# A change to a kernel

A Trainium2 kernel in raw Bass. Each change is traced through the code before it is run; then its result is given, and at the end why.

## The inputs

From the reference program:

~~~python
D_MODEL = 1024
BATCH = 1
SEQ = 1024
DEPTH = 1
D_MIX = D_MODEL
SSM_WIDTH = D_MIX // 2
SSM_GROUP = 16
SSM_GROUPS = SSM_WIDTH // SSM_GROUP
SSM_STATE = 64
MLA_HEADS = 4
QK_NOPE = 128
QK_ROPE = 64
QK_DIM = QK_NOPE + QK_ROPE
V_HEAD = 128
MLA_WIDTH = MLA_HEADS * V_HEAD
Q_LORA = 256
KV_LORA = 128
PLE_DIM = 256
ROPE_THETA = 10000.0
Q_BLOCK = 128
LN_EPS = 1e-5
RMS_EPS = 1e-6
DT_MIN = 1e-3
DT_MAX = 1e-1
MAX_POS_OFFSET = 4096
DEEPNORM_ALPHA = (2 * DEPTH) ** 0.25
DEEPNORM_BETA = (8 * DEPTH) ** -0.25
IN_SPLITS = (SSM_WIDTH, SSM_WIDTH, Q_LORA, KV_LORA, QK_ROPE, MLA_WIDTH)
D_IN = sum(IN_SPLITS)
IN_SPLIT_POINTS = tuple(int(v) for v in np.cumsum(IN_SPLITS)[:-1])
GRID_W = 64
HEAD_DIM = 64
N_HEADS_DIL = 8
N_HEADS_NA = 8
WIDTH_DIL = N_HEADS_DIL * HEAD_DIM
WIDTH_NA = N_HEADS_NA * HEAD_DIM
DIL_PATTERNS = ((128, 1), (512, 4), (2048, 16))
QUERY_BLOCK = 64
NA_ROWS_MAX = 8
NA_COLS = 16
T5_BUCKETS = 32
T5_MAX_DISTANCE = 1024
D_FF = 2816
CONV_WIDTH = 3
def setup_inputs(seed=0):
    out = dict(first_inputs(seed))
    for name, value in second_inputs(seed + 1).items():
        if name != "x":
            out[name + "_2"] = value
    return out
def setup_inputs(seed=0):
    import zlib
    import numpy as np
    out = dict(_drawn_inputs(seed))
    spreads = {}
    factors = {'a_re': 64.0,
     'a_im': 64.0,
     'log_dt': 64.0,
     'b_re': 64.0,
     'b_im': 64.0,
     'c_re': 64.0,
     'c_im': 64.0,
     'b_glu': 8.0,
     'q_norm_g': 8.0,
     'kv_norm_g': 8.0,
     'g_mix_2': 8.0,
     'g_ffn_2': 3.758,
     'conv_b_2': 8.0,
     'g_final_2': 2.704}
    for name, (base, spread) in spreads.items():
        noise = np.random.default_rng([zlib.crc32(name.encode()), seed]).standard_normal(out[name].shape)
        drawn = base * np.exp(spread * noise) if base else spread * noise
        out[name] = __import__('jax').numpy.asarray(drawn.astype(out[name].dtype))
    for name, factor in factors.items():
        out[name] = (out[name] * factor).astype(out[name].dtype)
    return out
~~~

## The kernel

This version passes the check below. Parts that the changes do not touch are left out, as marked.

~~~python
import math
from contextlib import ExitStack
import numpy as np
import concourse.bass as bass
from concourse import mybir
F32 = mybir.dt.float32
I32 = mybir.dt.int32
F32R = mybir.dt.float32r
ALU = mybir.AluOpType
ACT = mybir.ActivationFunctionType
P = 128
SEQ = 1024
D = 1024
FT = D // P
BANK = 512
PAGE = 1024
RING = 4
PAGES, FRONT = 50, 12
LN_EPS, RMS_EPS = 1e-5, 1e-6
ALPHA = 2.0 ** 0.25
MASKED = -1e30
GROUPS, GC, STATE = 32, 16, 64
PAIRS = GROUPS // 2
STEP = P // GC
CHUNKS = SEQ // STEP
MLA_HEADS = 4
MLA_SCALE = (128 + 64) ** -0.5
HEADS2, HD = 8, 64
N_UP = 22
# ... lines 30 to 35 left out
VEC = {}
# ... lines 37 to 43 left out
def program(nc, t, out):
    with ExitStack() as ctx:
        sems = {}
        def S(name):
            if name not in sems:
                sems[name] = ctx.enter_context(nc.semaphore(name))
            return sems[name]
        front = ctx.enter_context(nc.sbuf_tensor("front", [P, FRONT * PAGE], F32))
        back = ctx.enter_context(nc.sbuf_tensor("back", [P, (PAGES - FRONT) * PAGE], F32))
        pages_at = nc.sbuf_base - PAGES * PAGE * 4
        def cols(a, b, parts=P):
            if b <= FRONT * PAGE:
# ... lines 56 to 63 stand in the diff
        def page(a, n=1, off=0):
            return cols(a * PAGE + off, (a + n) * PAGE + off)
        def pages(a, n):
            return page(a, n).rearrange("p (k t) -> p k t", k=n)
        def two(b):
            return ps[:, b:b + 2, :].rearrange("p a b -> p (a b)")
        vec = sb("vec", N_VEC)
        ident = sb("ident", P)
        ones = sb("ones", P)
        rope_c = sb("rope_c", 2)
# ... lines 74 to 77 left out
        small = sb("small", 24 * PAIRS)
        ptab = sb("ptab", 2 * PAIRS * 9)
        dsk = sb("dsk", GROUPS)
# ... lines 81 to 91 left out
        XN = pages(4, FT)
# ... lines 93 to 95 left out
        GS = pages(16, 4)
# ... lines 97 to 101 left out
        GM = pages(24, 4)
# ... lines 103 to 106 left out
        TM = page(36, 4).rearrange("p (g n) -> p g n", g=GROUPS)
# ... lines 108 to 112 left out
        KB = cols(_bc + 1024, _bc + 1024 + 512).rearrange("p (i q c) -> p i q c", i=2, q=PAIRS)
        QN, QR, KN = pages(28, 4), pages(32, 4), pages(36, 4)
        VT = pages(40, 4).rearrange("p k (a d) -> p (k a) d", a=2)
# ... lines 116 to 122 stand in the diff
        x_dram = nc.dram_tensor("ssm_in_by_feature", (512, SEQ), F32, kind="Internal").ap()
# ... lines 124 to 126 left out
        OAT = pages(28, 4)
# ... lines 128 to 135 stand in the diff
        _pt = 36 * PAGE
        NPT = [[cols(_pt + 768 * k + 384 * i, _pt + 768 * k + 384 * (i + 1)) for i in range(2)] for k in range(2)]
        NB = cols(38 * PAGE, 41 * PAGE).rearrange("p (b i v r c) -> p b i v r c", b=2, i=2, v=2, r=16)
# ... lines 139 to 144 left out
        HV, HV2 = pages(24, FT), pages(20, FT)
# ... lines 146 to 151 stand in the diff
        relb, gains, zero = sb("relb", 8), sb("gains", 16), sb("zero", 1)
# ... lines 153 to 158 left out
        def one(view, m):
            return view[:, m:m + 1] if isinstance(m, int) else view[:, bass.ds(m, 1)]
# ... lines 161 to 166 stand in the diff
            return slice((k % 2) * BANK + k // 2 * P, (k % 2) * BANK + k // 2 * P + P)
# ... lines 168 to 315 left out
        def two_ranges(a, step):
# ... lines 317 to 323 stand in the diff
                    hp, b = divmod(u, 8)
                    first = dl_window(b)[0]
# ... lines 326 to 331 left out
                    for r in range(4):
                        for i in range(2):
                            h = slice(64 * i, 64 * i + 64)
                            at = b * P + 32 * r
# ... lines 336 to 340 left out
                if 0 <= t < DL_UNITS:
                    pe.wait_ge(S("dil_norm"), t + 1)
                    for i in range(2):
                        if t >= 1:
                            pe.wait_ge(S("dil_pt_dve" if i else "dil_pt_act"), t)
                        for j in range(4):
                            at = BANK * i + j * P
# ... lines 348 to 350 left out
                if 0 <= o < DL_UNITS:
# ... lines 352 to 357 left out
                    for j in range(2):
                        for i in range(2):
                            at = (2 * hp + i) * HD
# ... lines 361 to 363 left out
                    if o % 4 == 3:
                        for r in range(4):
                            for j in range(2):
# ... lines 367 to 373 stand in the diff
                                                   start=False, stop=r == 3 and j == 1, skip_group_check=True)
                    mm.then_inc(S("dil_out"), 1)
        def dl_dve(dve):
            for u in range(DL_UNITS + DL_OUT):
                if u < DL_UNITS:
# ... lines 379 to 384 left out
                    for i in range(2):
                        k = 2 * (u % 4) + i
                        near = dl_window(b)[2]
# ... lines 388 to 391 left out
                t = u - DL_TURN
# ... lines 393 to 399 stand in the diff
                    k = 2 * (u % 4)
                    dve.wait_ge(S("dil_exp"), 2 * u + 2)
                    dve.reciprocal(na_inv[:, k:k + 2], na_sum[:, k:k + 2]).then_inc(S("dil_inv"), 1)
        def dl_act(act):
            for u in range(DL_UNITS + DL_OUT):
# ... lines 405 to 411 left out
                t = u - DL_TURN
# ... lines 413 to 419 stand in the diff
                if o >= 0 and o % 4 == 3:
                    hp, half = divmod(o // 4, 2)
                    act.wait_ge(S("dil_out"), o + 1)
# ... lines 423 to 430 stand in the diff
                    x = DSC[u % 3][:, BANK * i:BANK * (i + 1)]
                    ins = pool.tensor_scalar(x, x, na_inv[:, k:k + 1], 1.0, ALU.mult, ALU.mult)
                ins.then_inc(S("dil_norm"), 1)
        def na_unit(u):
            hp, m = divmod(u, 8)
            first = max(m - 1, 0)
# ... lines 437 to 573 left out
        def norm_pe(pe, N, kts, src, ones_, centered, T, ready=None, parts=FT):
# ... lines 575 to 605 left out
        def norm_act(act, N, kts, src, dst, gain, bias, epscol, centered, T, then=None):
# ... lines 607 to 647 left out
        B_WOUT = 39
        B_WPG = B_WOUT + 16
        B_V1 = B_WPG + 16
        B_QK1 = B_V1 + 4
        B_V2 = B_QK1 + 16
        B_QK2 = B_V2 + 4
        B_MERGE = B_QK2 + 16
# ... lines 655 to 665 stand in the diff
                sp.dma_start(ring[:, b % RING, 0:cols], src).then_inc(S(f"w_landed{b % RING}"), 16)
            def loads(base, first, srcs):
                for j, (src, cols) in enumerate(srcs):
                    if not (isinstance(first, int) and first + j < RING):
                        sp.wait_ge(S("w_used"), first + (j - RING + 1))
                    load(base + j, None, src, cols)
            def tile_of(w, m):
                return (w[bass.ds(m, 1)].rearrange("a p n -> (a p) n"), w.shape[2])
# ... lines 674 to 679 left out
            with sp.Fori(1, 4) as i:
                loads(0, i * 8, w_in_blocks(i))
            loads(B_UKV, B_UKV, [tile_of(t["w_ukv"], 0)])
# ... lines 683 to 717 stand in the diff
                    at, a = (2 * hp + i) * 1024, DTAB[hp % 2] + 864 * i
                    sp.dma_start(cols(a, a + 384), bass.AP(dist_dram.tensor, at, [[1, 4], [4, 32], [1, 384]]))\
                        .then_inc(S(f"dist_table{hp % 2}"), 16)
                    sp.dma_start(cols(a + 384, a + 864), bass.AP(dist_dram.tensor, at + 512, [[0, 4], [1, 32], [1, 480]]))\
                        .then_inc(S(f"dist_table{hp % 2}"), 16)
# ... lines 723 to 734 stand in the diff
            for hp in range(4):
                if hp >= 2:
                    sp.wait_ge(S("na_scores_read"), 16 * (hp - 1))
                for i in range(2):
                    for r in range(16):
                        first = min(max(r - 4, 0), 8)
# ... lines 741 to 750 left out
            for k in range(FT):
                sp.wait_ge(S("norm_ready"), tiles_to("final", k + 1))
                sp.dma_start(out[k * P:(k + 1) * P, :], X4[:, k, :]).then_inc(S("out_written"), 16)
            sp.wait_ge(S("out_written"), 16 * FT)
        ADA_BLOCKS = [2 * i + 1 for i in range(16)] + [B_WOUT + 2 * i + 1 for i in range(16)] + \
# ... lines 756 to 762 stand in the diff
                b = ADA_BLOCKS[a]
                x = ring[:, b % RING, :]
                pool.wait_ge(S(f"w_landed{b % RING}"), 16 * (b // RING + 1))
                rows = x.rearrange("p (k n) -> p k n", k=FT)
                pool.tensor_tensor(rows, rows, csilu[:].unsqueeze(2).to_broadcast((P, FT, P)), ALU.mult)\
                    .then_inc(S("ada_step"), 1)
                for s, w in enumerate((512, 256)):
                    pool.wait_ge(S("ada_step"), 3 * a + s + 1)
# ... lines 771 to 781 stand in the diff
                    .then_inc(S("tm_landed"), 16)
# ... lines 783 to 794 left out
            for s in range(STEP):
                pool.dma_start(y_dram.rearrange("(g c) t -> c g t", c=GC)[:, :, s * CHUNKS:(s + 1) * CHUNKS],
                               UU[s * GC:(s + 1) * GC, :, :]).then_inc(S("y_in_dram"), 16)
# ... lines 798 to 801 left out
            pool.wait_ge(S("norm_ready"), tiles_to("q_norm", 2))
# ... lines 803 to 825 stand in the diff
                if its > 1:
                    with pool.Fori(1, its) as i:
# ... lines 828 to 854 stand in the diff
# ... lines 855 to 862 left out
        def _(act):
            for h in range(4):
# ... lines 865 to 879 stand in the diff
# ... lines 880 to 892 left out
            def ada_read(a0, n):
                act.wait_ge(S("ada_done"), ADA_STAGES.index((a0, n)) + 1)
# ... lines 895 to 937 left out
            for m in range(4):
                act.wait_ge(S("kv_tile"), m + 1)
                act.activation(KN[:, m, :], two(2 * (m % 2)), ACT.Copy).then_inc(S("kv_free"), 1)
            for kt in range(8):
                act.wait_ge(S("kv_tile"), 4 + kt + 1)
                act.activation(VT[:, kt, :], ps[:, kt % 4, :], ACT.Copy).then_inc(S("kv_free"), 1)
            for m in range(4):
                act.wait_ge(S("q_tile"), m + 1)
                act.activation(QN[:, m, :], two(2 * (m % 2)), ACT.Copy).then_inc(S("q_free"), 1)
            for k in range(4):
                act.activation(YF[:, k, :], YF[:, k, :], ACT.Gelu_apprx_tanh).then_inc(S("yg_ready"), 1)
            for m in range(4):
                act.wait_ge(S("glu_tile"), m + 1)
                if m >= 2:
                    act.wait_ge(S("glu_used"), m - 1)
                act.activation(page(20 + m % 2), two(2 * (m % 2)), ACT.Sigmoid, bias=V("b_glu", m))\
# ... lines 954 to 968 stand in the diff
            def high(k, ready, count, src):
                act.wait_ge(S(ready), count)
                act.activation(HH[k], src[:, k, :], ACT.Copy).then_inc(S("h_high"), 1)
            act.wait_ge(S("gains_made"), 1)
            act.wait_ge(S("norm_ready"), tiles_to("ln_1", FT))
            act.dma_start(x_spill, X2).then_inc(S("x2_spilled"), 16)
# ... lines 975 to 981 stand in the diff
            every4 = page(22)[0:HEADS2, 512:1024]
            act.activation(near[:, 191:256], ps[0:HEADS2, 5, 447:512], ACT.Copy).then_inc(S("dist_free"), 1)
            act.activation(near[:, 256:320], ps[0:HEADS2, 6, 0:64], ACT.Copy).then_inc(S("dist_free"), 1)
            act.activation(every4.rearrange("p (b x) -> p b x", b=4)[:, 0], far[:, 0], ACT.Copy).then_inc(S("dist_free"), 1)
            act.activation(every4[:, 128:239], far[:, 1, 0:111], ACT.Copy).then_inc(S("dist_free"), 1)
            act.activation(every4[:, 272:384], far[:, 2, 16:128], ACT.Copy).then_inc(S("dist_free"), 1)
            act.activation(every4[:, 384:512], far[:, 3], ACT.Copy).then_inc(S("dist_free"), 1)
            act.wait_ge(S("dist_free"), 6)
            act.dma_start(dist_dram, page(22)[0:HEADS2, :]).then_inc(S("dist_in_dram"), 16)
# ... lines 991 to 1071 left out
        def _(dve):
# ... lines 1073 to 1077 left out
            def tt(o, a, b, op):
                link(dve.tensor_tensor(o, a, b, op))
# ... lines 1080 to 1098 left out
            link(dve.memset(ones_kv[:], 1.0 / 128))
# ... lines 1100 to 1106 stand in the diff
            reduce_angle(sm(5), sm(9))
# ... lines 1108 to 1141 left out
            kre, kim = (sm(x).unsqueeze(2).to_broadcast((P, PAIRS, 8)) for x in (11, 12))
# ... lines 1143 to 1149 stand in the diff
                return x.unsqueeze(2).to_broadcast((P, PAIRS, n, GC))
# ... lines 1151 to 1184 left out
            while m < CHUNKS:
                t1 = page(28, 1).rearrange("p (q n) -> p q n", q=PAIRS)[:, :, 0:m]
                t2 = page(29, 1).rearrange("p (q n) -> p q n", q=PAIRS)[:, :, 0:m]
                cmul(EE[:, 0, :, m:2 * m], EE[:, 1, :, m:2 * m], EE[:, 0, :, 0:m], EE[:, 1, :, 0:m],
                     sm(8).unsqueeze(2).to_broadcast((P, PAIRS, m)),
                     sm(7).unsqueeze(2).to_broadcast((P, PAIRS, m)), t1, t2)
                cmul(sm(8), sm(7), sm(8), sm(7), sm(8), sm(7), sm(9), sm(10))
# ... lines 1192 to 1199 stand in the diff
            tt(GSB[0:GC, :, 0:GC], GSB[0:GC, :, 0:GC], dg, ALU.add)
# ... lines 1201 to 1217 left out
            dve.wait_ge(S("scanned"), 2 * PAIRS)
# ... lines 1219 to 1227 left out
            dve.sem_inc(S("dve_step"), 1)
# ... lines 1229 to 1235 stand in the diff
            dve.wait_ge(S("act_step"), ACT_STEP["rope_sin"])
            link(dve.tensor_scalar(SIN, SIN, rope_c[:, 1:2], None, ALU.mult))
# ... lines 1238 to 1245 left out
            dve.wait_ge(S("kr_landed"), 64)
# ... lines 1247 to 1260 left out
            for m in range(4):
                dve.wait_ge(S("glu_sig"), m + 1)
                tt(page(20 + m % 2), page(20 + m % 2), YF[:, m, :], ALU.mult)
                link(dve.tensor_tensor(GS[:, m, :].rearrange("p (n s) -> p s n", s=STEP),
                                       GS[:, m, :].rearrange("p (n s) -> p s n", s=STEP),
                                       page(20 + m % 2).rearrange("p (s n) -> p s n", s=STEP), ALU.mult))
# ... lines 1267 to 1284 stand in the diff
                        if m > 1:
# ... lines 1286 to 1294 left out
            def low(base, src):
                for k in range(FT):
                    dve.wait_ge(S("h_high"), base + k + 1)
                    dve.tensor_tensor(HL[k], src(k), HH[k].bitcast(F32), ALU.subtract)\
                        .then_inc(S("h_split"), 1)
# ... lines 1300 to 1380 left out
        def _(pe):
            def block_landed(b, q=None):
                pe.wait_ge(S(f"w_landed{b % RING}"), 16 * (b // RING + 1) if q is None else q * 16 + 16)
            def tile(bank, slot, rhs, kts=FT, at=0, start=True, stop=True, k0=0, step=P, give_back=False, ready=None,
                     between=None):
                for k in range(kts):
# ... lines 1387 to 1390 left out
                    for nt in range(2):
# ... lines 1392 to 1394 left out
                        if give_back and k == 0 and nt == 0:
                            mm.then_inc(S("w_used"), 1)
                return mm
            def ada_column(a, back):
                pe.wait_ge(S("ada_summed"), a + 1)
                a0, n = [x for x in ADA_STAGES if x[0] <= a][-1]
                if a == a0 and a > 0:
                    pe.wait_ge(S("ada_read"), ADA_STAGES.index((a0, n)))
                pe.matmul(ps[:, 4, a - a0:a - a0 + 1], ring[:, ADA_BLOCKS[a] % RING, 0:P], ones[:, 0:1],
                          start=True, stop=True).then_inc(S(back), 1)
            def ada_last(a, back, half_back):
                pe.wait_ge(S("ada_summed"), a + 1)
                n = [x for x in ADA_STAGES if x[0] <= a][-1][1]
                x, o = ring[:, ADA_BLOCKS[a] % RING, 0:P], ps[:, 4, n - 1:n]
                pe.matmul(o[0:64, :], x[:, 0:64], ones[:, 0:1], start=True, stop=True).then_inc(S(half_back), 1)
# ... lines 1410 to 1415 stand in the diff
                    block_landed(b)
                    if m >= 2:
                        pe.wait_ge(S(free), m - 1)
                    tile(2 * (m % 2), b % RING, rhs, ready=ready if m == 0 else None, give_back=m > 0,
                         between=(lambda: ada_column(a0 + m - 1, "w_used")) if m else None).then_inc(S(done), 1)
# ... lines 1421 to 1424 left out
            xn = lambda k: XN[:, k, :]
# ... lines 1426 to 1432 stand in the diff
                for j in range(4):
# ... lines 1434 to 1495 left out
            pe.sem_inc(S("w_used"), 1)
# ... lines 1497 to 1505 left out
            pe.sem_inc(S("w_used"), 1)
# ... lines 1507 to 1515 left out
            pe.sem_inc(S("w_used"), 1)
            pe.wait_ge(S("yg_ready"), 4)
            pe.wait_ge(S("qr_free"), 2)
            for m in range(4):
# ... lines 1520 to 1522 left out
                mm = tile(2 * (m % 2), (B_GLU + m // 2) % RING, lambda k: YF[:, k, :], kts=4,
                          at=(m % 2) * P, step=2 * P)
                mm.then_inc(S("glu_tile"), 1)
                if m % 2:
                    pe.wait_ge(S("glu_tile"), m + 1)
                    pe.sem_inc(S("w_used"), 1)
# ... lines 1529 to 1531 left out
            pe.wait_ge(S("mla_scores_read"), 32 + MLA_HEADS)
            pe.wait_ge(S("p_landed"), 16)
            for m in range(8):
                block_landed(B_PP + m // 4)
                if m >= 2:
                    pe.wait_ge(S("pp_free"), m - 1)
                mm = tile(2 * (m % 2), (B_PP + m // 4) % RING, lambda k: PT_IN[:, k, :], kts=2,
                          at=(m % 4) * P, step=BANK)
                mm.then_inc(S("pp_tile"), 1)
                if m % 4 == 3:
# ... lines 1542 to 1553 stand in the diff
            norm_pe(pe, "rms_mix", FT, None, ones[:], False, TEMPS_3)
# ... lines 1555 to 1557 left out
            for x in range(4):
                mm = pe.matmul(ps[0:HEADS2, 4 + x, :], relb[0:33, :], page(20, 2)[0:33, x * BANK:(x + 1) * BANK],
# ... lines 1560 to 1579 stand in the diff
                else:
                    bank = 5 + s % 3
                    if s < 8:
                        src = lambda j: DVT[:, j, :].rearrange("p (i x r) -> p r i x", i=2, r=4)[:, s // 2, s % 2, :]
                    else:
                        first = P * (s - 7) - 64 if s < 15 else (0, 1, 6, 7)[s - 15] * P
# ... lines 1586 to 1589 left out
            def qk_tiles(A, base, a0):
                sets, banks = (8, 2) if A == "na" else (19, 3)
                for m in range(8):
# ... lines 1593 to 1598 left out
                    tile3(2 * (m % 2), n % 2, "w_used" if m else None,
                          between=(lambda: ada_column(a0 + m - 1, "raw_used")) if m else None)\
# ... lines 1601 to 1629 left out
                pe.sem_inc(S("w_used"), 1)
# ... lines 1631 to 1666 left out
            pe.sem_inc(S("raw_used"), 1)
# ... lines 1668 to 1677 left out
                    tile3(2 * (j % 2), n % 2, None if start else "w_used", FT if start else None)\
# ... lines 1679 to 1683 left out
            pe.sem_inc(S("w_used"), 1)
# ... lines 1685 to 1695 left out
                        tile3(4 * j + 2 * half, n % 2, None if start else "w_used", 2 * FT if start else None)\
# ... lines 1697 to 1701 left out
            pe.sem_inc(S("w_used"), 1)
# ... lines 1703 to 1729 left out
    def cols(v):
        return v.reshape(-1, P).T
# ... lines 1732 to 1761 left out
        "w_ada": tiled(g["w_ada_2"][0]), "w_glu": tiled(g["w_glu"][0], 2 * P),
        "w_uq": tiled(_np.concatenate([uq_plain, uq_rot, halves(uq_rot)], axis=1), 512),
        "w_ukv": tiled(ukv, 1024), "w_pp": tiled(g["w_pp"][0], 512),
        "w_out": tiled(g["w_out"][0]), "w_pg": tiled(g["w_pg"][0]),
# ... lines 1766 to 1790 left out
        "w_qk_dil": tiled(_np.concatenate([dq, dk], axis=1)), "w_v_dil": by_two(dv),
        "w_qk_na": tiled(_np.concatenate([nq, nk], axis=1)), "w_v_na": by_two(nv),
# ... lines 1793 to 1809 left out
~~~

## The check

Each version is built for the chip and then run in the instruction-level simulator with its race detector on. The run must end, and the outputs must be finite and agree with the reference within bounds. A version can fail by a data race, a semaphore race, a deadlock, NaN or inf, wrong values, a read of memory that it has not written, or a refusal by the build. The simulator fills memory that was never written with NaN and refuses most reads of bytes that still belong to an earlier tile.

## Change 1, to the kernel above

~~~diff
--- before.py
+++ after.py
@@ -56,8 +56,8 @@
                 return front[0:parts, a:b]
             return back[0:parts, a - FRONT * PAGE:b - FRONT * PAGE]
         def rounded_pages(name, a, n):
-            return [nc.alloc_sbuf_tensor_at(f"{name}_{k}", [P, PAGE], F32R,
-                                            offset=pages_at + (a + k) * PAGE * 4)[:, :] for k in range(n)]
+            return [nc.alloc_sbuf_tensor_at(f"{name}_{k}", [P, PAGE], F32R, offset=pages_at + at * PAGE * 4)[:, :]
+                    for k, at in enumerate(range(a, a + n) if isinstance(a, int) else a)]
         ps = ctx.enter_context(nc.psum_tensor("ps", [P, 8, BANK], F32))
         def sb(name, cols, dt=F32):
             return ctx.enter_context(nc.sbuf_tensor(f"sb_{name}", [P, cols], dt))
@@ -116,7 +116,7 @@
         KROT, CM = page(44), page(45)
         COS, SIN = page(48), page(49)
         OBUF = [page(12 + i).rearrange("p (k d) -> p k d", k=8) for i in range(2)]
-        PP, PT_IN = pages(28, FT), pages(36, 2)
+        PP, PT_IN = pages(28, FT), pages(20, 2)
         X2, X2_SUM = pages(42, FT), page(15)
         def sm(x):
             return small[:, x * PAIRS:(x + 1) * PAIRS]
@@ -128,8 +128,8 @@
         DQ, DK, DVT = pages(28, 4), pages(24, 4), pages(38, 4)
         DV = cols(12 * PAGE, 12 * PAGE + 19 * BANK).rearrange("p (s d) -> p s d", s=19)
         DTAB = [32 * PAGE, 12 * PAGE + 19 * BANK]
-        DSC = [page(34 + k) for k in range(3)]
-        DPT, DPC = 37 * PAGE, 38 * PAGE
+        DSC = [page(35), page(37), page(38)]
+        DPT, DPC = 39 * PAGE, 40 * PAGE
         QN2, ONT = pages(12, 4), pages(16, 4)
         NSC = [cols(32 * PAGE + 768 * k, 32 * PAGE + 768 * (k + 1)) for k in range(2)]
         NP = [cols(32 * PAGE + 768 * k, 32 * PAGE + 768 * (k + 1)) for k in range(2, 5)]
@@ -146,6 +146,11 @@
         X3, X4 = pages(12, FT), pages(4, FT)
         HH, HL = rounded_pages("h_high", 4, FT), rounded_pages("h_low", 42, FT)
         WR = rounded_pages("w_parts", 34, 4)
+        WR_1 = rounded_pages("w_parts_1", 36, 4)
+        MH, ML = rounded_pages("mix_high", (15, 46, 48, 49, 42, 43, 44, 45), 8), \
+            rounded_pages("mix_low", (16, 17, 18, 19, 24, 25, 26, 27), 8)
+        UH, UL = rounded_pages("u_high", (12, 13, 14, 20, 21, 22, 23, 40), 8), \
+            rounded_pages("u_low", (16, 17, 18, 19, 24, 25, 26, 27), 8)
         AR = rounded_pages("ffn_parts", 38, 4)
         x_spill = nc.dram_tensor("residual", (D, SEQ), F32, kind="Internal").ap()\
             .rearrange("(k p) t -> p k t", p=P)
@@ -161,6 +166,7 @@
         DVE_STEP = {n: i + 1 for i, n in enumerate((
             "dt_are", "theta_reduced", "w_table", "cp_table", "tables_built", "g_skip", "states_ready",
             "angle_reduced", "cm_zero", "rotary_ready"))}
+        POOL_STEP = {"tm_zero": 1, "zero": 2, "relb_ones": 7, "dist_masked": 8}
         ACT_STEP = {"c_ready": 1, "dt_ready": 2, "mag_ready": 3, "sin_ready": 5, "rope_sin": 7}
         block = ctx.enter_context(nc.Block())
         def turned_at(k):
@@ -317,7 +323,7 @@
             return cols(a, a + 2 * step).rearrange("p (i s) -> p i s", i=2)[:, :, 0:256]
         def dl_turned(u, i):
             near = DPT + 512 * (u % 2) + 256 * i
-            return two_ranges(near, DPC + 512 * (u % 8) + 256 * i - near)
+            return two_ranges(near, DPC + 512 * (u % 4) + 256 * i - near)
         def dl_pe(pe):
             for u in range(DL_UNITS + DL_OUT):
                 if u < DL_UNITS:
@@ -367,7 +373,7 @@
                                 for i in range(2):
                                     at = (2 * hp + i) * HD
                                     y = ps[64 * i:64 * i + 64, 6 + g % 2, :].rearrange("p (b q) -> p b q", b=4)
-                                    x = cols(DPC + 2048 * (g % 2), DPC + 2048 * (g % 2) + 2048)\
+                                    x = cols(DPC, DPC + 2048)\
                                         .rearrange("p (b i q) -> p i b q", b=4, i=2)
                                     q = slice(P * j + 32 * r, P * j + 32 * r + 32)
                                     mm = pe.matmul(y[:, :, 32 * r:32 * r + 32], DV[:, 2 * r + j, at:at + HD], x[:, i, :, q],
@@ -393,7 +399,7 @@
                 if 0 <= t < DL_UNITS:
                     dve.wait_ge(S("dil_turned"), 2 * t + 2)
                     if t >= 2:
-                        dve.wait_ge(S("dil_out"), t - 1)
+                        dve.wait_ge(S("dil_out"), t if t % 4 == 0 else t - 1)
                     dve.tensor_copy(dl_turned(t, 1), ps[:, 5, :].rearrange("p (i s) -> p i s", i=2))\
                         .then_inc(S("dil_pt_dve"), 1)
                 if u < DL_UNITS:
@@ -413,7 +419,7 @@
                 if 0 <= t < DL_UNITS:
                     act.wait_ge(S("dil_turned"), 2 * t + 1)
                     if t >= 2:
-                        act.wait_ge(S("dil_out"), t - 1)
+                        act.wait_ge(S("dil_out"), t if t % 4 == 0 else t - 1)
                     act.activation(dl_turned(t, 0), ps[:, 4, :].rearrange("p (i s) -> p i s", i=2), ACT.Copy)\
                         .then_inc(S("dil_pt_act"), 1)
                 o = u - DL_OUT
@@ -423,8 +429,10 @@
                     act.activation(OAT[:, hp, BANK * half:BANK * (half + 1)].rearrange("p (b j r) -> p b r j", b=4, r=4),
                                    ps[:, 6 + o // 4 % 2, :].rearrange("p (b r j) -> p b r j", b=4, r=4),
                                    ACT.Copy).then_inc(S("dil_out_read"), 1)
-        def dl_pool(pool):
+        def dl_pool(pool, then):
             for u in range(DL_UNITS):
+                if u == 8:
+                    then()
                 pool.wait_ge(S("dil_inv"), u + 1)
                 for i in range(2):
                     k = 2 * (u % 4) + i
@@ -655,11 +663,11 @@
         B_WOUT2 = B_MERGE + 24
         B_UP = B_WOUT2 + 8
         B_DOWN = B_UP + 2 * N_UP
-        KINDS = (["split"] * 4 + ["split", "raw"] * 8) * 2 + \
+        KINDS = ["split", "raw"] * 16 + (["split"] * 4 + ["split", "raw"] * 8) * 2 + \
             ["split", "split", "raw"] * 8 + ["split"] * (8 + 2 * N_UP + N_UP)
-        assert len(KINDS) == B_DOWN + N_UP - B_V1
+        assert len(KINDS) == B_DOWN + N_UP - B_WOUT
         def nth(b):
-            return KINDS[:b - B_V1].count(KINDS[b - B_V1])
+            return KINDS[:b - B_WOUT].count(KINDS[b - B_WOUT])
         @block.sync
         def _(sp):
             def load(b, q, src, cols=PAGE):
@@ -683,35 +691,29 @@
             loads(B_UQ, B_UQ, [tile_of(t["w_uq"], m) for m in range(2)])
             loads(B_GLU, B_GLU, [tile_of(t["w_glu"], m) for m in range(2)])
             loads(B_PP, B_PP, [tile_of(t["w_pp"], m) for m in range(2)])
-            def with_ada(base, w, m0, ada0, its):
-                with sp.Fori(0, its) as i:
-                    blocks_ = []
-                    for j in range(4):
-                        blocks_ += [tile_of(w, i * 4 + (m0 + j)), tile_of(t["w_ada"], i * 4 + (ada0 + j))]
-                    loads(base, i * 8 + base, blocks_)
-            with_ada(B_WOUT, t["w_out"], 0, 16, 2)
-            with_ada(B_WPG, t["w_pg"], 0, 24, 2)
             def slot_free(b):
                 o = b - RING
-                if o < B_V1:
+                if o < B_WOUT:
                     return "w_used", o + 1
-                return ("w_split" if KINDS[o - B_V1] == "split" else "raw_used"), nth(o) + 1
+                return ("w_split" if KINDS[o - B_WOUT] == "split" else "raw_used"), nth(o) + 1
             def stage(b0, per, its, srcs):
                 for j, (src, cols) in enumerate(srcs(0)):
                     name, count = slot_free(b0 + j)
                     sp.wait_ge(S(name), count)
                     load(b0 + j, None, src, cols)
                 if its > 1:
-                    kinds = KINDS[b0 - B_V1:b0 - B_V1 + per]
+                    kinds = KINDS[b0 - B_WOUT:b0 - B_WOUT + per]
                     more = {"w_split": kinds.count("split"), "raw_used": kinds.count("raw")}
                     with sp.Fori(1, its) as i:
                         for j, (src, cols) in enumerate(srcs(i)):
                             name, count = slot_free(b0 + per + j)
                             sp.wait_ge(S(name), i * more[name] + (count - more[name]))
                             load(b0 + j, None, src, cols)
-            def qk_blocks(w, ada0):
+            def ada_blocks(w, ada0):
                 return lambda i: [x for j in range(4) for x in (tile_of(w, i * 4 + j),
                                                                 tile_of(t["w_ada"], i * 4 + (ada0 + j)))]
+            stage(B_WOUT, 8, 2, ada_blocks(t["w_out"], 16))
+            stage(B_WPG, 8, 2, ada_blocks(t["w_pg"], 24))
             stage(B_V1, 4, 1, lambda i: [tile_of(t["w_v_dil"], b) for b in range(4)])
             def dist_tables(hp):
                 for i in range(2):
@@ -723,12 +725,12 @@
             sp.wait_ge(S("dist_in_dram"), 16)
             dist_tables(0)
             dist_tables(1)
-            stage(B_QK1, 8, 2, qk_blocks(t["w_qk_dil"], 32))
+            stage(B_QK1, 8, 2, ada_blocks(t["w_qk_dil"], 32))
             stage(B_V2, 4, 1, lambda i: [tile_of(t["w_v_na"], b) for b in range(4)])
             for hp in range(2, 4):
                 sp.wait_ge(S("dil_scores_read"), 16 * (hp - 1))
                 dist_tables(hp)
-            stage(B_QK2, 8, 2, qk_blocks(t["w_qk_na"], 40))
+            stage(B_QK2, 8, 2, ada_blocks(t["w_qk_na"], 40))
             sp.wait_ge(S("na_bias_empty"), 4)
             sp.dma_start(COLM, bass.AP(t["na_masks"].tensor, 8 * 704 + 40, [[0, 16], [704, 8], [1, 24]]))\
                 .then_inc(S("colm_landed"), 16)
@@ -756,7 +758,7 @@
             [b0 + 2 * i + 1 for b0 in (B_QK1, B_QK2) for i in range(8)]
         ADA_STAGES = [(0, 16), (16, 8), (24, 8), (32, 8), (40, 8)]
         def ada_given(a):
-            return ADA_BLOCKS[a] + 1 if a < 32 else a - 31
+            return ADA_BLOCKS[a] + 1 if a < 16 else a - 15
         @block.gpsimd
         def _(pool):
             def ada_sum(a):
@@ -771,11 +773,11 @@
                     pool.tensor_tensor(x[:, 0:w], x[:, 0:w], x[:, w:2 * w], ALU.add).then_inc(S("ada_step"), 1)
                 pool.wait_ge(S("ada_step"), 3 * a + 3)
                 pool.tensor_tensor(x[:, 0:P], x[:, 0:P], x[:, P:2 * P], ALU.add).then_inc(S("ada_summed"), 1)
-            pool.memset(TM, 0.0).then_inc(S("tm_zero"), 1)
+            pool.memset(TM, 0.0).then_inc(S("pool_step"), 1)
             pool.wait_ge(S("act_step"), ACT_STEP["c_ready"])
             for a in range(8):
                 ada_sum(a)
-            pool.wait_ge(S("tm_zero"), 1)
+            pool.wait_ge(S("pool_step"), POOL_STEP["tm_zero"])
             pool.wait_ge(S("dve_step"), DVE_STEP["g_skip"])
             for s in range(STEP):
                 pool.dma_start(TM[s * GC:(s + 1) * GC, :, s * GC:P], GSB[0:GC, :, 0:P - s * GC])\
@@ -803,23 +805,32 @@
             for half in range(2):
                 pool.dma_start(page(46)[64 * half:64 * half + 64, :], KR[0:64, :]).then_inc(S("kr_landed"), 16)
                 pool.dma_start(page(47)[64 * half:64 * half + 64, :], KR[64:128, :]).then_inc(S("kr_landed"), 16)
+            pool.memset(zero[:], 0.0).then_inc(S("pool_step"), 1)
+            pool.wait_ge(S("pool_step"), POOL_STEP["zero"])
+            pool.wait_ge(S("glu_used"), 4)
+            for k in range(4):
+                pool.tensor_tensor(MH[k], GS[:, k, :], zero[:, 0:1].to_broadcast((P, PAGE)), ALU.add)\
+                    .then_inc(S("pool_step"), 1)
+                pool.wait_ge(S("pool_step"), POOL_STEP["zero"] + k + 1)
+                pool.tensor_tensor(ML[k], GS[:, k, :], MH[k].bitcast(F32), ALU.subtract).then_inc(S("gs_split"), 1)
             pool.wait_ge(S("mla_out"), 32)
             pool.dma_start(PT_IN, t["pT"].rearrange("(k p) t -> p k t", p=P)).then_inc(S("p_landed"), 16)
             def split(b, i=0, per=0):
-                n, more = nth(b), KINDS[b - B_V1:b - B_V1 + per].count("split")
+                n, more = nth(b), KINDS[b - B_WOUT:b - B_WOUT + per].count("split")
                 pool.wait_ge(S(f"w_landed{b % RING}"), i * (16 * per // RING) + 16 * (b // RING + 1))
                 if (n >= 2 or per) and b < B_DOWN + 2:
-                    pool.wait_ge(S("w_used"), i * more + (B_V1 + n - 1))
+                    pool.wait_ge(S("w_used"), i * more + (B_WOUT + n - 1))
                 elif b >= B_DOWN + 2:
                     pool.wait_ge(S("down_used"), 2 * (b - B_DOWN) - 2)
                 raw = ring[:, b % RING, :]
-                pool.tensor_tensor(WR[n % 2], raw, zero[:, 0:1].to_broadcast((P, PAGE)), ALU.add)\
+                parts = WR_1 if b < B_V1 else WR
+                pool.tensor_tensor(parts[n % 2], raw, zero[:, 0:1].to_broadcast((P, PAGE)), ALU.add)\
                     .then_inc(S("w_high"), 1)
                 pool.wait_ge(S("w_high"), i * more + (n + 1))
-                pool.tensor_tensor(WR[2 + n % 2], raw, WR[n % 2].bitcast(F32),
+                pool.tensor_tensor(parts[2 + n % 2], raw, parts[n % 2].bitcast(F32),
                                    ALU.subtract).then_inc(S("w_split"), 1)
             def split_stage(b0, per, its):
-                kinds = KINDS[b0 - B_V1:b0 - B_V1 + per]
+                kinds = KINDS[b0 - B_WOUT:b0 - B_WOUT + per]
                 for j in range(per):
                     if kinds[j] == "split":
                         split(b0 + j)
@@ -828,27 +839,26 @@
                         for j in range(per):
                             if kinds[j] == "split":
                                 split(b0 + j, i, per)
-            pool.memset(zero[:], 0.0).then_inc(S("relb_ones"), 1)
-            pool.memset(relb[0:33, :], 1.0).then_inc(S("relb_ones"), 1)
-            pool.wait_ge(S("kr_landed"), 64)
-            pool.memset(page(22)[0:HEADS2, :], MASKED).then_inc(S("dist_masked"), 1)
-            pool.wait_ge(S("relb_ones"), 2)
+            for j in range(16):
+                split(B_WOUT + 2 * j)
+                ada_sum(16 + j)
+            pool.memset(relb[0:33, :], 1.0).then_inc(S("pool_step"), 1)
+            pool.wait_ge(S("pool_step"), POOL_STEP["relb_ones"])
             pool.dma_start(relb[0:32, :], t["rel_bias"]).then_inc(S("relb_landed"), 16)
-            pool.wait_ge(S("kr_landed"), 64)
-            pool.wait_ge(S("mla_out_read"), 32)
+            pool.wait_ge(S("pg_tile"), 8)
+            pool.memset(page(22)[0:HEADS2, :], MASKED).then_inc(S("pool_step"), 1)
             pool.dma_start(page(20, 2)[0:33, :], t["onehot"]).then_inc(S("onehot_landed"), 16)
-            for a in range(16, 32):
-                ada_sum(a)
             pool.wait_ge(S("ple_ready"), 8)
             split_stage(B_V1, 4, 1)
             for j in range(8):
                 split(B_QK1 + 2 * j)
                 ada_sum(32 + j)
-            dl_pool(pool)
+            dl_pool(pool, lambda: split(B_V2))
             pool.wait_ge(S("dil_out_read"), 8)
             for k in range(4):
                 pool.memset(NB[:, k // 2, k % 2, 0], MASKED).then_inc(S("na_bias_empty"), 1)
-            split_stage(B_V2, 4, 1)
+            for b in range(1, 4):
+                split(B_V2 + b)
             for j in range(8):
                 split(B_QK2 + 2 * j)
                 ada_sum(40 + j)
@@ -865,15 +875,15 @@
                 act.dma_start(XN[:, 2 * h:2 * h + 2, :], t["xT"].rearrange("(k p) t -> p k t", p=P)
                               [:, 2 * h:2 * h + 2, :]).then_inc(S(f"x_landed{h}"), 16)
             act.dma_start(vec[:], t["vec"]).then_inc(S("vec_landed"), 16)
-            act.dma_start(ident[:], t["ident"]).then_inc(S("ident_landed"), 16)
-            act.dma_start(small[:, 0:3 * PAIRS], t["ssm"][:, 0:3 * PAIRS]).then_inc(S("ssm_landed"), 16)
+            act.dma_start(ident[:], t["ident"]).then_inc(S("consts_landed"), 16)
+            act.dma_start(small[:, 0:3 * PAIRS], t["ssm"][:, 0:3 * PAIRS]).then_inc(S("consts_landed"), 16)
             act.dma_start(BC, t["ssm"][:, 3 * PAIRS:].rearrange("p (i q c) -> p i q c", i=4, q=PAIRS))\
-                .then_inc(S("bc_landed"), 16)
-            act.dma_start(dsk[0:GC, :], t["dsk"]).then_inc(S("dsk_landed"), 16)
-            act.dma_start(rope_c[:], t["rope_c"]).then_inc(S("rope_c_landed"), 16)
+                .then_inc(S("consts_landed"), 16)
+            act.dma_start(dsk[0:GC, :], t["dsk"]).then_inc(S("consts_landed"), 16)
+            act.dma_start(rope_c[:], t["rope_c"]).then_inc(S("consts_landed"), 16)
             act.wait_ge(S("vec_landed"), 16)
             act.activation(csilu[:], VV("c"), ACT.Silu).then_inc(S("act_step"), 1)
-            act.wait_ge(S("ssm_landed"), 16)
+            act.wait_ge(S("consts_landed"), 80)
             act.activation(sm(3), sm(2), ACT.Exp).then_inc(S("act_step"), 1)
             act.wait_ge(S("dve_step"), DVE_STEP["dt_are"])
             act.activation(sm(6), sm(4), ACT.Exp).then_inc(S("act_step"), 1)
@@ -954,15 +964,19 @@
                     .then_inc(S("glu_sig"), 1)
             act.wait_ge(S("glu_used"), 4)
             attention_act(act, "mla", BUFS_1, mla_items()[0], MLA_SCALE)
+            act.wait_ge(S("mla_scores_read"), 32 + MLA_HEADS)
             for m in range(8):
                 act.wait_ge(S("pp_tile"), m + 1)
                 act.activation(PP[:, m, :], two(2 * (m % 2)), ACT.Copy).then_inc(S("pp_free"), 1)
+                if m % 2:
+                    act.activation(MH[4 + m // 2], GM[:, m // 2, :], ACT.Copy).then_inc(S("gm_high"), 1)
+            for m in range(8):
+                act.wait_ge(S("u_ready"), m + 1)
+                act.activation(UH[m], XN[:, m, :], ACT.Copy).then_inc(S("u_high"), 1)
             ada_read(16, 8)
             for m in range(8):
                 act.wait_ge(S("pg_tile"), m + 1)
-                if m >= 2:
-                    act.wait_ge(S("ple_ready"), m - 1)
-                act.activation(page(24 + m % 2), two(2 * (m % 2)), ACT.Sigmoid).then_inc(S("pg_free"), 1)
+                act.activation(X2[:, m, :], two(2 * (m % 2)), ACT.Sigmoid).then_inc(S("pg_free"), 1)
             ada_read(24, 8)
             norm_act(act, "ln_1", FT, lambda k: X2[:, k, :], lambda k: X2[:, k, :],
                      lambda k: V("ln_g", k), lambda k: V("ln_b", k), 0, True, TEMPS_3)
@@ -975,7 +989,7 @@
             norm_act(act, "rms_mix", FT, lambda k: X2[:, k, :], lambda k: HV[:, k, :],
                      lambda k: gains[:, k:k + 1], lambda k: ada[:, k:k + 1], 1, False, TEMPS_3,
                      lambda k: high(k, "norm_ready", tiles_to("rms_mix", k + 1), HV))
-            act.wait_ge(S("dist_masked"), 1)
+            act.wait_ge(S("pool_step"), POOL_STEP["dist_masked"])
             act.wait_ge(S("dist_tile"), 1)
             far = ps[0:HEADS2, 4:8, :].rearrange("p b (x f) -> p b x f", f=4)[:, :, :, 3]
             near = page(22)[0:HEADS2, 0:512]
@@ -1100,7 +1114,7 @@
             dve.memset(eps[:, 0:1], LN_EPS).then_inc(S("eps_set"), 1)
             dve.memset(eps[:, 1:2], RMS_EPS).then_inc(S("eps_set"), 1)
             dve.sem_inc(S("ones_set"), 1)
-            dve.wait_ge(S("ssm_landed"), 16)
+            dve.wait_ge(S("consts_landed"), 80)
             dve.wait_ge(S("act_step"), ACT_STEP["dt_ready"])
             dve.tensor_tensor(sm(4), sm(3), sm(0), ALU.mult).then_inc(S("dve_step"), 1)
             tt(sm(5), sm(3), sm(1), ALU.mult)
@@ -1143,7 +1157,7 @@
             ckre, ckim = smalls(4, 8), smalls(5, 8)
             cmul(ckre, ckim, pre[:, :, 0:8][:, :, ::-1], pim[:, :, 0:8][:, :, ::-1], kre, kim,
                  smalls(6, 8), smalls(7, 8))
-            dve.wait_ge(S("bc_landed"), 16)
+            dve.wait_ge(S("consts_landed"), 80)
             def steps_by_channels(x, n):
                 return x.unsqueeze(3).to_broadcast((P, PAIRS, n, GC))
             def channels_by_steps(x, n):
@@ -1192,8 +1206,8 @@
                 m *= 2
             dve.sem_inc(S("dve_step"), 1)
             dve.wait_ge(S("ssm_ps_read"), 16)
-            dve.wait_ge(S("dsk_landed"), 16)
-            dve.wait_ge(S("ident_landed"), 16)
+            dve.wait_ge(S("consts_landed"), 80)
+            dve.wait_ge(S("consts_landed"), 80)
             dg = cols(_bc, _bc + GROUPS * GC, GC).rearrange("p (g c) -> p g c", g=GROUPS)
             tt(dg, ident[0:GC, 0:GC].unsqueeze(1).to_broadcast((GC, GROUPS, GC)),
                dsk[0:GC, :].unsqueeze(2).to_broadcast((GC, GROUPS, GC)), ALU.mult)
@@ -1229,7 +1243,7 @@
             pos_i = page(47).bitcast(I32)
             dve.wait_ge(S("pos_landed"), 16)
             link(dve.tensor_copy(COS, pos_i))
-            dve.wait_ge(S("rope_c_landed"), 16)
+            dve.wait_ge(S("consts_landed"), 80)
             link(dve.tensor_scalar(COS, COS, rope_c[:, 0:1], None, ALU.mult))
             reduce_angle(COS, SIN)
             dve.sem_inc(S("dve_step"), 1)
@@ -1267,18 +1281,22 @@
                 dve.sem_inc(S("glu_used"), 1)
             dve.wait_ge(S("cm_landed"), 16)
             attention_dve(dve, "mla", BUFS_1, *mla_items(), MLA_SCALE, lambda i: None)
-            for i in range(2):
-                for j in range(4):
-                    m = 4 * i + j
-                    dve.wait_ge(S("wo_tile"), m + 1)
-                    dve.scalar_tensor_tensor(XN[:, m, :], XN[:, m, :], ALPHA, two(2 * (m % 2)),
-                                             ALU.mult, ALU.add).then_inc(S("u_ready"), 1)
+            for k in range(4):
+                dve.wait_ge(S("gm_high"), k + 1)
+                dve.tensor_tensor(ML[4 + k], GM[:, k, :], MH[4 + k].bitcast(F32), ALU.subtract).then_inc(S("gm_split"), 1)
+            for m in range(8):
+                dve.wait_ge(S("wo_tile"), m + 1)
+                dve.scalar_tensor_tensor(XN[:, m, :], XN[:, m, :], ALPHA, two(2 * (m % 2)),
+                                         ALU.mult, ALU.add).then_inc(S("u_ready"), 1)
+            for k in range(8):
+                dve.wait_ge(S("u_high"), k + 1)
+                dve.tensor_tensor(UL[k], XN[:, k, :], UH[k].bitcast(F32), ALU.subtract).then_inc(S("u_split"), 1)
             for i in range(2):
                 for j in range(4):
                     m = 4 * i + j
                     dve.wait_ge(S("pg_free"), m + 1)
-                    tt(page(24 + m % 2), page(24 + m % 2), PP[:, m, :], ALU.mult)
-                    dve.tensor_tensor(X2[:, m, :], XN[:, m, :], page(24 + m % 2), ALU.add)\
+                    tt(X2[:, m, :], X2[:, m, :], PP[:, m, :], ALU.mult)
+                    dve.tensor_tensor(X2[:, m, :], XN[:, m, :], X2[:, m, :], ALU.add)\
                         .then_inc(S("ple_ready"), 1)
                     dve.wait_ge(S("ple_ready"), m + 1)
                     if m:
@@ -1410,6 +1428,30 @@
                 pe.matmul(o[64:P, :], x[:, 64:P], ones[:, 0:1], start=True, stop=True).then_inc(S(back), 1)
                 pe.wait_ge(S(back), ada_given(a))
                 pe.sem_inc(S("ada_done"), 1)
+            def products(bank, w_high, w_low, high, low, give_back=None, ready=None, low_ready=None, between=None):
+                late = low_ready is not None
+                turn = [(k, late) for k in range(FT)] + [(k, False) for k in range(FT) if late]
+                for at, (k, first) in enumerate(turn):
+                    second = late and not first
+                    if ready and not second:
+                        ready(k)
+                    if second:
+                        low_ready(k)
+                    if between and at == FT // 2:
+                        between()
+                    for n, (w_, x_) in enumerate(((w_high, high), (w_high, low), (w_low, high))):
+                        if (n == 1) if first else (n != 1) if second else False:
+                            continue
+                        for nt in range(2):
+                            mm = pe.matmul(ps[:, bank + nt, :], w_[:, k * P:(k + 1) * P],
+                                           x_[k][:, nt * BANK:(nt + 1) * BANK],
+                                           start=at == 0 and n == 0, stop=at == len(turn) - 1 and n == (1 if late else 2))
+                            if give_back and at == 0 and n == 0 and nt == 0:
+                                mm.then_inc(S(give_back), 1)
+                return mm
+            def tile3(bank, slot, give_back=None, waits=None, between=None):
+                ready = None if waits is None else lambda k: pe.wait_ge(S("h_split"), waits + k + 1)
+                return products(bank, WR[slot], WR[2 + slot], HH, HL, give_back, ready, None, between)
             def with_ada(tiles, base, a0, done, free, rhs, ready=None):
                 for m in range(*tiles):
                     b = base + 2 * m
@@ -1426,7 +1468,7 @@
             with_ada((0, 8), 0, 0, "z_tile", "z_free", xn,
                      lambda k: pe.wait_ge(S("norm_ready"), tiles_to("ln_emb", k + 1)))
             pe.wait_ge(S("dve_step"), DVE_STEP["w_table"])
-            pe.wait_ge(S("ident_landed"), 16)
+            pe.wait_ge(S("consts_landed"), 80)
             for x in range(8):
                 if x >= 2:
                     pe.wait_ge(S("ssm_ps_read"), x - 1)
@@ -1542,12 +1584,21 @@
                     pe.wait_ge(S("pp_tile"), m + 1)
                     pe.sem_inc(S("w_used"), 1)
             pe.wait_ge(S("pp_free"), 8)
-            mixed = lambda k: GS[:, k, :] if k < 4 else GM[:, k - 4, :]
-            with_ada((0, 8), B_WOUT, 16, "wo_tile", "u_ready", mixed)
-            ada_last(23, "w_used", "w_used")
-            pe.wait_ge(S("u_ready"), 8)
-            with_ada((0, 8), B_WPG, 24, "pg_tile", "pg_free", xn)
-            ada_last(31, "w_used", "w_used")
+            def mixed(k):
+                pe.wait_ge(S("gs_split" if k < 4 else "gm_split"), k % 4 + 1)
+            def split_with_ada(base, a0, done, free, high, low, ready, low_ready=None):
+                for m in range(8):
+                    n = nth(base + 2 * m)
+                    pe.wait_ge(S("w_split"), n + 1)
+                    if m >= 2:
+                        pe.wait_ge(S(free), m - 1)
+                    products(2 * (m % 2), WR_1[n % 2], WR_1[2 + n % 2], high, low, "w_used" if m else None,
+                             None if m else ready, None if m else low_ready,
+                             (lambda: ada_column(a0 + m - 1, "raw_used")) if m else None).then_inc(S(done), 1)
+                ada_last(a0 + 7, "raw_used", "w_used")
+            split_with_ada(B_WOUT, 16, "wo_tile", "u_ready", MH, ML, mixed)
+            split_with_ada(B_WPG, 24, "pg_tile", "pg_free", UH, UL, lambda k: pe.wait_ge(S("u_high"), k + 1),
+                           lambda k: pe.wait_ge(S("u_split"), k + 1))
             pe.wait_ge(S("ada_read"), 3)
             norm_pe(pe, "ln_1", FT, lambda k: X2_SUM, ones[:], True, TEMPS_3,
                     lambda k: pe.wait_ge(S("tile_added"), FT - 1), 1)
@@ -1560,20 +1611,6 @@
                                start=True, stop=True)
             mm.then_inc(S("dist_tile"), 1)
             pe.wait_ge(S("dist_free"), 6)
-            def tile3(bank, slot, give_back=None, waits=None, between=None):
-                for k in range(FT):
-                    if between and k == FT // 2:
-                        between()
-                    if waits is not None:
-                        pe.wait_ge(S("h_split"), waits + k + 1)
-                    for n, (w_, x_) in enumerate(((0, HH), (0, HL), (2, HH))):
-                        for nt in range(2):
-                            mm = pe.matmul(ps[:, bank + nt, :], WR[slot + w_][:, k * P:(k + 1) * P],
-                                           x_[k][:, nt * BANK:(nt + 1) * BANK],
-                                           start=k == 0 and n == 0, stop=k == FT - 1 and n == 2)
-                            if give_back and k == 0 and n == 0 and nt == 0:
-                                mm.then_inc(S(give_back), 1)
-                return mm
             def values_turned(A, s):
                 if A == "na":
                     src, bank = lambda j: VTR[:, j, s * P:(s + 1) * P], 5 + s % 2
~~~

### Trace

1. Hunks in order.
 - `rounded_pages` takes page lists.
 - `PT_IN` goes to pages 20-21. `DSC` is 35, 37, 38; `DPT` is 39; `DPC` is 40.
 - New `WR_1` (36-39), `MH`, `ML`, `UH`, `UL`, and `POOL_STEP`.
 - `dl_turned` uses `u % 4`, and the dil copies wait on `dil_out` `t if t % 4 == 0`.
 - `dl_pool` runs `split(B_V2)` at u == 8.
 - `KINDS` starts at `B_WOUT`; the loader uses `stage` for w_out and w_pg; `ada_given` changes.
 - Pool gains the GS split and the weight splits, and its memsets are reordered.
 - Five constant DMAs share `consts_landed`.
 - ACT makes `MH[4..7]` and `UH`, and its sigmoid goes to X2. DVE makes `ML[4..7]` and `UL`.
 - PE gets `products` and `split_with_ada`; the explicit `pe.wait_ge(S("u_ready"), 8)` is removed.

2. `consts_landed`: ident, small, BC, dsk and rope_c give 5 × 16 = 80, and every wait asks for 80. The Trainium skill's DMA page warns that intermediate values of a shared semaphore say nothing about which transfer landed. Only the full total is tested here, so this closes.

3. `pool_step`: TM memset 1, zero 2, four MH writes 3 to 6, relb 7, page 22 memset 8. The waits ask 1, 2, `2 + k + 1` (3..6), 7 and 8. All increments come from Pool instructions, with a wait on each before the next except ahead of 7. The relb memset follows the wait for 6. Closed.

4. Ring accounting. `B_WOUT` = 39. Blocks 39..42 wait `w_used` 36..39. Block 43 waits for the first split, `w_split` 1; block 44 waits `raw_used` 1. In the loop trip i=1, j=0, block 47 reuses block 43, whose nth is 2: count 3, more 4, giving 4 + (3 - 4) = 3. That is right.
 For `w_used`, each stage gives 7 by `give_back` and 1 by `half_back` in `ada_last(a0 + 7, "raw_used", "w_used")`, so 8. For `raw_used`, 7 columns and the last half give 8, and `ada_given(23)` = 8, `ada_given(31)` = 16. The second half matmul carries `raw_used`, so the raw slot is not given back early. Split n=2 waits `w_used` 40, which comes at tile 1's first matmul, after tile 0. V1's first split has n=16 and waits 54; the total after w_pg is 55. Counts agree.

5. Who overwrites what in SBUF? `MH[0..3]` (15, 46, 48, 49) are written by Pool after `glu_used` 4, which DVE gives after its rotary work and gating. Whether `BUFS_1` uses those pages is left out. `WR_1` on 36-39 follows `mla_out` 32 on Pool, after the KN reads. `MH[4..7]` on 42-45 come after ACT's `mla_scores_read` 36. `ML` lies in place over GS and GM, each written after its own `MH` entry exists. `UL` shares `ML`'s pages, but DVE writes it after waiting `wo_tile` 8. `UH` pages 20-21 hold `PT_IN`, whose last reader is behind ACT's `pp_tile` 8. The sigmoid into X2 pages 42-49 follows `pg_tile` 1, which comes after every w_out matmul in PE order. Page 22's memset and the onehot load follow `pg_tile` 8, hence all UH reads. These close on the printed lines.

6. Dilated part. `DPC` now holds 4 slots of 512 columns, 2048 in all, pages 40-41. Unit 4 overwrites unit 0 and waits `dil_out` 4, the group's last output; units 5, 6, 7 are later on the same engines. Split n for `B_V2` is 16 + 4 + 8 = 28, even, so it writes pages 34 and 36; DTAB ends before page 34, and `DSC` avoids both. Could the larger wait cycle with PE? That depends on `DL_TURN` and `DL_OUT`, which are left out.

7. `products` flags. With `late`, turn has 16 entries: 8 first passes with n = 0 and 2, then 8 second passes with n = 1. Start is at entry 0, n = 0; stop is at entry 15, n = 1. Every product appears once and each bank begins with a start. `between` fires at entry 4. For m=0 it is None; for m=1, `ada_column(24)` waits `ada_read` 2. Arithmetic holds.

8. PSUM handover between w_out and w_pg. Both stages use banks `2 * (m % 2)` and the next. In w_out, tile 6 goes to banks 0-1 after `u_ready` 5, tile 7 to banks 2-3 after `u_ready` 6. DVE reads `two(2 * (m % 2))`, giving `u_ready` 7 for tile 6 and 8 for tile 7. So PE leaves w_out knowing only that six reads are complete.
 What stands before w_pg tile 0's first write to bank 0? `if m >= 2` skips the `free` wait. `w_split` for n=8 comes from Pool. Then `ready(0)` waits `u_high` 1.

9. Does one of those carry `u_ready` 7? ACT's `UH[0]` copy waits `u_ready` 1 only, so `u_high` 1 carries `u_ready` 1. Pool's split n=8 waits `w_landed` and `w_used` 46, given by PE at tile 7's first matmul. `ada_last(23)` waits `ada_summed` 24, from Pool, and `raw_used` 8, from PE itself. The SP load of block 55 waits `w_split` 7. None of these passes through the DVE read of tile 6. The `ada_read` 2 wait falls in tile 1.

10. Follow it. PE's first matmul of w_pg tile 0 writes bank 0, start set, over the columns that DVE's `scalar_tensor_tensor` with m=6 reads. `ready(6)` and `ready(7)` do ask `u_high` 7 and 8, but after entries 0..5 have written both banks. Tile 1 in banks 2-3 is safe, since `u_high` 8 has been waited by then. The Trainium skill's PSUM page says a TensorE write and a VectorE read on the same bank and quadrant are not arbitrated by hardware and must be guarded by semaphore. In time, tile 7's 48 matmuls normally give DVE room, but a duration is not an order.

11. Forecast by weight. The unordered write of banks 0-1 against DVE's read of w_out tile 6 follows from the printed lines on every schedule, as a missing edge. The cycle in the dilated part and overlaps with left-out buffers are only possibilities. A detector that follows semaphore edges should report a data race on PSUM at the start of w_pg.

Verdict before the run: it fails with a data race (chance of passing: 17 in 100).

### Result

The version failed with a data race.

~~~text
PsumBankConflict: PSUM bank conflict (core 0): PE WRITE(ps) and the earlier DVE READ(ps) both use PSUM bank 0, partitions 0-31, and nothing orders them: the earlier instruction is DVE instruction #521 and engine PE is only synchronized with DVE instructions through #520.
Prior Instruction I-4461 : DVE TensorScalarPtr wait:S[wo_tile]>=7 out=[dt.float32@front_set+10240:[[12288, 128], [1, 1024]]] in=[dt.float32@front_set+10240:[[12288, 128], [1, 1024]], 1.189207115002721, dt.float32@ps_set:[[4096, 128], [1, 1024]]] op0=AluOpType.mult reverse0=False op1=AluOpType.add reverse1=False apply_transpose=False is_tensor_scalar_addr=False is_scalar_tensor_tensor=True is_tensor_tensor_scan=False negate_second_output=False  update:S[u_ready]++1
Current Instruction I-7616 :  PE Matmult wait:S[u_high]>=1 out=[dt.float32@ps_set:[[4096, 128], [1, 512]]] in=[dt.float32r@u_high_0_89_set:[[1024, 128], [1, 512]], dt.float32r@w_parts_1_0_69_set:[[1024, 128], [1, 128]]] start_tensor_calc=True stop_tensor_calc=False tile_size=(128, 128) tile_position=(0, 0) 
~~~

## Trying a fix

Steps 8 to 10 found it: PE I-7616, waiting only `u_high` 1, writes bank 0 unordered with DVE #521, I-4461, which reads w_out tile 6. The removed `pe.wait_ge(S("u_ready"), 8)` must return before w_pg; the w_out entry already has `pp_free` 8.

~~~diff
--- before.py
+++ after.py
@@ -1598,4 +1598,5 @@
                 ada_last(a0 + 7, "raw_used", "w_used")
             split_with_ada(B_WOUT, 16, "wo_tile", "u_ready", MH, ML, mixed)
+            pe.wait_ge(S("u_ready"), 8)
             split_with_ada(B_WPG, 24, "pg_tile", "pg_free", UH, UL, lambda k: pe.wait_ge(S("u_high"), k + 1),
                            lambda k: pe.wait_ge(S("u_split"), k + 1))
~~~

Count 8 follows DVE's reads of both last w_out tiles, so banks 0 to 3 are free before w_pg. DVE needs only `wo_tile` 8 for it, already given by PE, so no cycle arises. The run stopped here, so later parts are untested: the `dil_out` wait at `t % 4 == 0` could deadlock if `DL_OUT` exceeds `DL_TURN` by two, and the new page placements could still overlap something left out. A pass remains more likely. Chance of passing: 77 in 100.

The patched version passed the check.

The pass confirms that the restored wait is enough in this check; the patched version was not run on a chip. The patch cures the fault but adds a little more order than needed: tile 0 writes banks 0-1, for which `u_ready` 7 would do, so its overlap with DVE's read of tile 7 is given up. The forecast's deadlock over `DL_OUT` and `DL_TURN` was a guess at left-out lines; it did not appear.

## Why change 1 failed

`split_with_ada` waits `pe.wait_ge(S(free), m - 1)` only for `m >= 2`, so a stage never awaits its own last two tiles. Before the change, the explicit wait between the two stages closed this handover.

The deciding rule is in the message, and the Trainium skill's PSUM page agrees: TensorE and VectorE on one bank and quadrant are not arbitrated, and a collision gives an error and wrong reads. A start matmul could also overwrite unread sums. A chip is exposed; how often timing would let it strike is not run.

The trace in hindsight. Steps 8 to 10 decided it: step 8 found the missing `u_ready` 7, and step 9 excluded the other paths.

Step 3 is false where it says "with a wait on each before the next except ahead of 7". The wait `POOL_STEP["zero"] + k + 1` with k=3 is 6 and stands ahead of the relb memset, so there is no exception.

Step 5's overlap with `BUFS_1` and step 6's possible cycle rested on left-out lines. The patched version keeps both, so in the simulator neither fails. Step 10's "normally give DVE room" was a guess about time that the verdict did not use.

To carry over. When a stage-wide wait is replaced by per-tile waits that skip the first two tiles, check that each of those tiles still waits for the last reader of its PSUM banks in the previous stage. A wait on a copy converted by another engine counts only for the source tiles that this engine has waited for.
